# A change to a kernel

A Trainium2 kernel in raw Bass. Each change is traced through the code before it is run; then its result is given, and at the end why.

## The inputs

From the reference program:

~~~python
D_MODEL = 1024
BATCH = 1
SEQ = 256
DEPTH = 2
GMLP_GROUPS = 8
GMLP_GROUP_DIM = 64
GMLP_WIDTH = GMLP_GROUPS * GMLP_GROUP_DIM
CHUNK = 128
MLA_HEADS = 8
QK_NOPE_DIM = 64
QK_ROPE_DIM = 32
V_HEAD_DIM = 64
Q_LORA_RANK = 384
KV_LORA_RANK = 256
QK_HEAD_DIM = QK_NOPE_DIM + QK_ROPE_DIM
MLA_WIDTH = MLA_HEADS * V_HEAD_DIM
ROPE_THETA = 10000.0
Q_BLOCK = 128
IN_SPLITS = (
    GMLP_WIDTH,
    2 * GMLP_WIDTH,
    2 * GMLP_WIDTH + Q_LORA_RANK,
    2 * GMLP_WIDTH + Q_LORA_RANK + KV_LORA_RANK,
    2 * GMLP_WIDTH + Q_LORA_RANK + KV_LORA_RANK + QK_ROPE_DIM,
    2 * GMLP_WIDTH + Q_LORA_RANK + KV_LORA_RANK + QK_ROPE_DIM + D_MODEL,
)
IN_TOTAL = 2 * GMLP_WIDTH + Q_LORA_RANK + KV_LORA_RANK + QK_ROPE_DIM + 2 * D_MODEL
DENSE_FF = 2752
N_EXPERTS = 8
TOP_K = 2
EXPERT_FF = 3584
MOE_BLOCK = 128
N_DENSE = (DEPTH + 1) // 2
N_MOE = DEPTH // 2
EPS = 1e-6
kernel_name = "hybrid_gmlp_mla_moe_block"
_drawn_inputs = setup_inputs
def setup_inputs(seed: int = 0) -> dict:
    key = jax.random.key(seed)
    ks = iter(jax.random.split(key, 32))
    L, D = DEPTH, D_MODEL
    def nrm(shape, scale):
        return jax.random.normal(next(ks), shape, jnp.float32) * scale
    return {
        "x": nrm((BATCH, SEQ, D), 1.0),
        "c": nrm((BATCH, D), 1.0),
        "positions": jnp.broadcast_to(jnp.arange(SEQ, dtype=jnp.int32)[None, :], (BATCH, SEQ)),
        "ada_w": nrm((L, D, 6 * D), D ** -0.5),
        "ada_b": nrm((L, 6 * D), 0.02),
        "norm_mix_pre": 1.0 + nrm((L, D), 0.05),
        "norm_mix_post": 1.0 + nrm((L, D), 0.05),
        "norm_ffn_pre": 1.0 + nrm((L, D), 0.05),
        "norm_ffn_post": 1.0 + nrm((L, D), 0.05),
        "w_in": nrm((L, D, IN_TOTAL), D ** -0.5),
        "gmlp_ln_g": 1.0 + nrm((L, GMLP_WIDTH), 0.05),
        "gmlp_ln_b": nrm((L, GMLP_WIDTH), 0.02),
        "gmlp_ws": nrm((L, GMLP_GROUPS, CHUNK, CHUNK), CHUNK ** -0.5),
        "gmlp_bs": 1.0 + nrm((L, GMLP_GROUPS, CHUNK), 0.02),
        "mla_q_norm": 1.0 + nrm((L, Q_LORA_RANK), 0.05),
        "mla_w_uq": nrm((L, Q_LORA_RANK, MLA_HEADS * QK_HEAD_DIM), Q_LORA_RANK ** -0.5),
        "mla_kv_norm": 1.0 + nrm((L, KV_LORA_RANK), 0.05),
        "mla_w_ukv": nrm((L, KV_LORA_RANK, MLA_HEADS * (QK_NOPE_DIM + V_HEAD_DIM)), KV_LORA_RANK ** -0.5),
        "w_branch_a": nrm((L, GMLP_WIDTH, D), GMLP_WIDTH ** -0.5),
        "w_branch_b": nrm((L, MLA_WIDTH, D), MLA_WIDTH ** -0.5),
        "w_out": nrm((L, D, D), D ** -0.5),
        "ffn_w_gate": nrm((N_DENSE, D, DENSE_FF), D ** -0.5),
        "ffn_w_up": nrm((N_DENSE, D, DENSE_FF), D ** -0.5),
        "ffn_w_down": nrm((N_DENSE, DENSE_FF, D), DENSE_FF ** -0.5),
        "moe_router": nrm((N_MOE, D, N_EXPERTS), D ** -0.5),
        "moe_router_bias": nrm((N_MOE, N_EXPERTS), 0.01),
        "moe_w1": nrm((N_MOE, N_EXPERTS, D, EXPERT_FF), D ** -0.5),
        "moe_w3": nrm((N_MOE, N_EXPERTS, D, EXPERT_FF), D ** -0.5),
        "moe_w2": nrm((N_MOE, N_EXPERTS, EXPERT_FF, D), EXPERT_FF ** -0.5),
    }
def setup_inputs(seed=0):
    import zlib
    import numpy as np
    out = dict(_drawn_inputs(seed))
    spreads = {}
    factors = {'mla_q_norm': 5.888, 'gmlp_ln_b': 2.67}
    for name, (base, spread) in spreads.items():
        noise = np.random.default_rng([zlib.crc32(name.encode()), seed]).standard_normal(out[name].shape)
        drawn = base * np.exp(spread * noise) if base else spread * noise
        out[name] = __import__('jax').numpy.asarray(drawn.astype(out[name].dtype))
    for name, factor in factors.items():
        out[name] = (out[name] * factor).astype(out[name].dtype)
    return out
~~~

## The kernel

This version passes the check below. Parts that the changes do not touch are left out, as marked.

~~~python
from contextlib import ExitStack
import numpy as np
import concourse.bass as bass
from concourse import mybir
P = 128
D = 1024
SEQ = 256
T = SEQ // P
K = D // P
L = 2
GROUPS, GDIM = 8, 64
GW = GROUPS * GDIM
HEADS, NOPE, ROPE, VD = 8, 64, 32, 64
QKD = NOPE + ROPE
QR, KVR = 384, 256
QC, KC = QR // P, KVR // P
LATC = QC + KC
HALF = ROPE // 2
# ... lines 19 to 28 left out
ITEMS = EXPERTS + SPARE
CH = 2048
NRAW, NSPLIT = 7, 3
PER_ITEM = 6 * NG
# ... lines 33 to 38 stand in the diff
i32 = mybir.dt.int32
ALU = mybir.AluOpType
ACT = mybir.ActivationFunctionType
AX = mybir.AxisListType.X
SH_M, SC_M, G_M, SH_F, SC_F, G_F = range(6)
COL_C = 0
COL_ADA = COL_C + K
COL_NORM = COL_ADA + L * 6 * K
# ... lines 47 to 65 left out
def ffn_chunks():
    out = []
    for j in range(FG):
        out += [(f"fg{j}", "w_fg", (0, j), CH), (f"fu{j}", "w_fu", (0, j), CH)]
        if j:
            out.append((f"fd{j - 1}", "w_fd", (0, j - 1), CH))
    return out + [(f"fd{FG - 1}", "w_fd", (0, FG - 1), CH)]
WEIGHTS = mixer_chunks(0) + ffn_chunks() + mixer_chunks(1)
CHUNK = {name: s for s, (name, _, _, _) in enumerate(WEIGHTS)}
# ... lines 75 to 87 stand in the diff
        out.append(("w", s, 0))
    return out
STREAM = stream()
RAW_OF = {(kind, n, q): r for r, (kind, n, q) in enumerate(STREAM)}
# ... lines 92 to 106 stand in the diff
    if kind == "w2":
        c = 6 * (g + 1) + 4 + half
    else:
        c = 6 * g + (0 if kind == "w1" else 2) + half
# ... lines 111 to 123 left out
X_BANKS = [(0, 1, 2, 3)] * 4
# ... lines 125 to 131 left out
def build(nc, A, out):
    with ExitStack() as ctx:
        def sb(name, shape, dt=f32):
            return ctx.enter_context(nc.sbuf_tensor(name, shape, dt))
        def sem(name):
            return ctx.enter_context(nc.semaphore(name))
        raw = sb("raw", [P, NRAW, CH])
        hi = sb("hi", [P, NSPLIT, CH], f32r)
        lo = sb("lo", [P, NSPLIT, CH], f32r)
        x = sb("x_tok", [P, T, D])
        r2 = sb("r2", [P, T * D])
        r3 = sb("r3", [P, T * D])
        r4 = sb("r4", [P, 4 * 512])
        r5 = sb("r5", [P, T * HEADS * VD])
# ... lines 146 to 152 stand in the diff
        cact = sb("silu_c", [P, K])
        AB = sb("scale_shift", [P, 2 * L, 2, K])
        ident = sb("ident", [P, P])
        ones = sb("ones", [P, P])
        before = sb("before", [P, P])
# ... lines 158 to 161 left out
        cosT, sinT = (sb(n, [P, T, HALF]) for n in ("cos", "sin"))
# ... lines 163 to 183 left out
        ps = ctx.enter_context(nc.psum_tensor("ps", [P, 8, 512], f32))
# ... lines 185 to 188 left out
        hf = r3[:, 0:K * SEQ].rearrange("p (k s) -> p k s", k=K)
# ... lines 190 to 192 left out
        pT = r3[:, 0:4 * 512].rearrange("p (u s) -> p u s", u=4)
        lat = r4[:, 0:T * LATC * P].rearrange("p (t d) -> p t d", t=T)
        S = r4[:, :].rearrange("p (u s) -> p u s", u=4)
        v_tok = r5[:, :].rearrange("p (t d) -> p t d", t=T)
        qT = r6[0:QKD, 0:HEADS * SEQ].rearrange("p (h s) -> p h s", h=HEADS)
        kT = r6[0:QKD, HEADS * SEQ:2 * HEADS * SEQ].rearrange("p (h s) -> p h s", h=HEADS)
        ln_g, ln_b = r6[:, HEADS * SEQ:HEADS * SEQ + GW], r6[:, HEADS * SEQ + GW:HEADS * SEQ + 2 * GW]
        o_tok = r6[:, 0:T * GW].rearrange("p (t d) -> p t d", t=T)
# ... lines 201 to 207 stand in the diff
        slots_i, eidx_i = r4[:, 0:P].bitcast(i32), r4[:, P:P + EXPERTS].bitcast(i32)
        tok_i = r4[:, P + EXPERTS:P + EXPERTS + T].bitcast(i32)
        ang = r4[:, 2 * P:2 * P + T * HALF].rearrange("p (t d) -> p t d", t=T)
        hs = [(r2 if g == NG - 1 else r3)[:, at:at + GRP] for g in range(NG)
              for at in [0 if g == NG - 1 else 1024 + GRP * (g % 2)]]
        def col(at, n=1):
            return cols[:, at:at + n]
        consts_in, small_in = sem("consts_in"), sem("small_in")
        x_in = sem("x_in")
        raw_full = [sem(f"raw_full{i}") for i in range(NRAW)]
        hi_done = sem("hi_done")
        raw_done = sem("raw_done")
# ... lines 220 to 227 stand in the diff
        hf_ready, hth_ready, ht_ready = sem("hf_ready"), sem("hth_ready"), sem("ht_ready")
        lat_copied, vu_done, lat_ready, latT_full = (sem(n) for n in ("lat_copied", "vu_done", "lat_ready", "latT_full"))
        latTh_ready, latT_ready = sem("latTh_ready"), sem("latT_ready")
        attn_copied, qk_ready, k_full = sem("attn_copied"), sem("qk_ready"), sem("k_full")
        qT_full, kT_full, qT_copied, kT_copied = (sem(n) for n in ("qT_full", "kT_full", "qT_copied", "kT_copied"))
        vn_ready, z_full, uz_ready = sem("vn_ready"), sem("z_full"), sem("uz_ready")
        sc_full, s_ready, nmx_ready, p_ready = (sem(n) for n in ("sc_full", "s_ready", "nmx_ready", "p_ready"))
        pT_full, pT_copied, o_full, o_ready = (sem(n) for n in ("pT_full", "pT_copied", "o_full", "o_ready"))
        brT_full, brTh_ready, brT_ready = sem("brT_full"), sem("brTh_ready"), sem("brT_ready")
        sig_done, mg_done, mth_ready, mt_ready = (sem(n) for n in ("sig_done", "mg_done", "mth_ready", "mt_ready"))
        y_full, x_done, sum_ready = sem("y_full"), sem("x_done"), sem("sum_ready")
        silu_done, hb_done, hbh_ready, hb_ready = (sem(n) for n in ("silu_done", "hb_done", "hbh_ready", "hb_ready"))
        router_full, ex_in, ex_done, sel_ready, count_full, pos_ready, gates_ready, route_ready = (
            sem(n) for n in ("router_full", "ex_in", "ex_done", "sel_ready", "count_full", "pos_ready", "gates_ready",
                             "route_ready"))
        m_pos, m_gath, m_xf, m_xh, m_x = (sem(n) for n in ("m_pos", "m_gath", "m_xf", "m_xh", "m_x"))
        m_gt, m_gtc, m_silu, m_hb, m_t, m_hh, m_h = (sem(n) for n in ("m_gt", "m_gtc", "m_silu", "m_hb", "m_t", "m_hh", "m_h"))
        m_yc, m_sc, m_acc = sem("m_yc"), sem("m_sc"), sem("m_acc")
        xn_ready, xn_out, y_zero = sem("xn_ready"), sem("xn_out"), sem("y_zero")
        first_hot, idx_full, idx_ready = sem("first_hot"), sem("idx_full"), sem("idx_ready")
        rows_in, rows_out, y_in = sem("rows_in"), sem("rows_out"), sem("y_in")
        out_done = sem("out_done")
        v_step, v_loop, v_rows = sem("v_step"), sem("v_loop"), sem("v_rows")
        p_step = sem("p_step")
        block = ctx.enter_context(nc.Block())
# ... lines 253 to 269 stand in the diff
                    sp.wait_ge(raw_done, i * PER_ITEM + (NR + c - NRAW + 1))
                    e = expert - 1 if before_ else expert
                    src = A["moe_" + kind]
                    src = src[e, g, half] if isinstance(e, int) else \
                        src[bass.ds(e, 1), g, half, :, :].rearrange("e p n -> p (e n)")
                    slot = (NR + c) % NRAW
                    sp.dma_start(raw[:, slot, :], src).then_inc(raw_full[slot], 16)
# ... lines 277 to 280 left out
            sp.wait_ge(route_ready, 1)
# ... lines 282 to 287 left out
            for t in range(T):
                sp.wait_ge(x_done, 2 * L * T - T + 1 + t)
                sp.dma_start(out[0, t * P:(t + 1) * P, :], x[:, t, :]).then_inc(out_done, 16)
            sp.wait_ge(out_done, 16 * T)
        @block.gpsimd
        def _(pool):
            pool.dma_start(pos_i[:, :], A["positions"]).then_inc(small_in, 16)
            pool.dma_start(rb[:, :], A["router_bias"].to_broadcast([P, EXPERTS])).then_inc(small_in, 16)
            def load_ws(l):
                pool.dma_start(r7[:, :], A["ws"][l]).then_inc(ws_in, 16)
            def load_ln(l):
                pool.dma_start(ln_g, A["ln_g"][l:l + 1].to_broadcast([P, GW])).then_inc(ln_in, 16)
                pool.dma_start(ln_b, A["ln_b"][l:l + 1].to_broadcast([P, GW])).then_inc(ln_in, 16)
            def load_post(dst, name, l, s):
                pool.dma_start(dst[:, :], A[name][l:l + 1].to_broadcast([P, D])).then_inc(s, 16)
# ... lines 303 to 307 left out
            pool.memset(ident[:, :], 0.0).then_inc(p_step, 1)
            pool.memset(ones[:, :], 1.0).then_inc(p_step, 1)
# ... lines 310 to 322 left out
            pool.affine_select(out=ident[:, :], in_=ident[:, :], compare_op=ALU.not_equal, fill=1.0, base=0,
                               pattern=[[-1, P]], channel_multiplier=1).then_inc(pool_setup, 1)
            pool.affine_select(out=before[:, :], in_=before[:, :], compare_op=ALU.is_gt, fill=0.0, base=0,
                               pattern=[[1, P]], channel_multiplier=-1).then_inc(pool_setup, 1)
            pool.affine_select(out=mask[:, P:2 * P], in_=mask[:, P:2 * P], compare_op=ALU.is_ge, fill=NEG, base=0,
                               pattern=[[-1, P]], channel_multiplier=1).then_inc(pool_setup, 1)
            pool.affine_select(out=lt_mask[:, :, :], in_=lt_mask[:, :, :], compare_op=ALU.is_gt, fill=0.0, base=0,
                               pattern=[[1, EXPERTS], [-1, EXPERTS]], channel_multiplier=0).then_inc(pool_setup, 1)
            pool.tensor_copy(slots[:, :], slots_i).then_inc(pool_setup, 1)
            pool.tensor_copy(eidx[:, :], eidx_i).then_inc(pool_setup, 1)
            def link(ins):
                steps[0] += 1
                ins.then_inc(p_step, 1)
                pool.wait_ge(p_step, steps[0])
# ... lines 337 to 363 left out
            m.then_inc(ang_ready, 1)
            pool.wait_ge(raw_done, RAW_OF["ada", 1, 3])
# ... lines 366 to 380 left out
            pool.memset(r6[:, 0:T * D], 0.0).then_inc(y_zero, 1)
            pool.wait_ge(y_zero, 1)
            pool.dma_start(rows_y[0:SEQ].rearrange("(t p) d -> p t d", p=P), y_exp).then_inc(rows_out, 16)
# ... lines 384 to 386 left out
            for i in range(EXPERTS):
                if i + 1 < EXPERTS:
# ... lines 389 to 393 left out
                    pool.indirect_dma_start(out=rows_y, out_offset=bass.IndirectOffsetOnAxis(ap=sidx[:, i % 2:i % 2 + 1], axis=0),
                                            in_=r5[:, :], in_offset=None, compute_op=ALU.add).then_inc(rows_out, 16)
            pool.wait_ge(rows_out, 16 * EXPERTS)
            pool.dma_start(y_exp, rows_y[0:SEQ].rearrange("(t p) d -> p t d", p=P)).then_inc(y_in, 16)
        @block.scalar
        def _(act):
            done = [0]
            def hi_part(s):
                r = RAW_OF["w", s, 0]
                e = WEIGHTS[s][3]
                act.wait_ge(raw_full[r % NRAW], 16 * (r // NRAW + 1))
                if s >= NSPLIT:
                    act.wait_ge(used, s - NSPLIT + 1)
                act.activation(hi[:, s % NSPLIT, 0:e], raw[:, r % NRAW, 0:e], ACT.Copy).then_inc(hi_done, 1)
            def upto(name, ahead=2):
                while done[0] < min(CHUNK[name] + ahead + 1, NW):
                    hi_part(done[0])
                    done[0] += 1
            def need(name):
                act.wait_ge(used, CHUNK[name] + 1)
            def item_hi(i, lo_c, hi_c):
                for c in range(lo_c, hi_c):
                    slot, s = (NR + c) % NRAW, (NW + c) % NSPLIT
                    act.wait_ge(raw_full[slot], i * (16 * PER_ITEM // NRAW) + 16 * ((NR + c) // NRAW + 1))
                    act.wait_ge(used, i * PER_ITEM + (NW + c - NSPLIT + 1))
                    act.activation(hi[:, s, :], raw[:, slot, :], ACT.Copy).then_inc(hi_done, 1)
            roots, xs = [0], [0]
            def root(n, at=0):
                roots[0] += 1
                act.wait_ge(var_ready, roots[0])
                act.activation(rstd[:, at:at + n], ms[:, at:at + n], ACT.Sqrt).then_inc(rstd_ready, 1)
            def square(src, t, at):
                act.activation(scratch[:, t, :].rearrange("p (c s) -> p c s", c=2), src, ACT.Square, scale=D ** -0.5,
                               accum_out=ms[:, at:at + 1]).then_inc(sq_done, 1)
# ... lines 428 to 434 left out
            def y_norm(n, name):
                for t in range(T):
                    if t == 0:
                        act.wait_ge(y_full, n + 1)
                    else:
# ... lines 440 to 463 stand in the diff
                upto(f"m{l}.kr1")
                need(f"m{l}.kr1")
                for t in range(T):
                    bank = [6, 0][t]
                    act.activation(lat[:, t, QR:QR + KVR], ps[:, bank, 0:KVR], ACT.Copy)
                    act.activation(qk[:, t, HEADS, NOPE:QKD], ps[:, bank, KVR:KVR + ROPE], ACT.Copy).then_inc(lat_copied, 1)
                root(2 * T)
                upto(f"m{l}.v1")
# ... lines 472 to 474 left out
                for kk in range(LATC):
                    act.wait_ge(latT_full, 3 * l + kk // 2 + 1)
                    at = COL_QN + l * QC + kk if kk < QC else COL_KVN + l * KC + kk - QC
                    act.activation(bTh[:, kk, :], ps[:, [5, 6, 0][kk // 2], (kk % 2) * SEQ:(kk % 2 + 1) * SEQ],
                                   ACT.Identity, scale=col(at)).then_inc(latTh_ready, 1)
# ... lines 480 to 506 left out
                def exps(u):
                    heads, keys = (4, P) if u < 2 else (2, SEQ)
                    act.wait_ge(nmx_ready, 6 * l + UNIT_AT[u] + 1)
                    for h in range(heads):
                        m = act.activation(S[:, u % 4, h * keys:(h + 1) * keys], S[:, u % 4, h * keys:(h + 1) * keys],
                                           ACT.Exp, bias=nmx[:, u, h:h + 1], scale=QKD ** -0.5,
                                           accum_out=psum_p[:, u, h:h + 1])
# ... lines 514 to 561 left out
            def ffn():
                h_hi(1)
                for j in range(FG):
# ... lines 565 to 570 left out
                    for i in (2 * j, 2 * j + 1):
# ... lines 572 to 574 left out
                        act.activation(bTh[:, i % K, :], r4[:, (i % 4) * SEQ:(i % 4 + 1) * SEQ], ACT.Copy).then_inc(hbh_ready, 1)
# ... lines 576 to 587 left out
            def gather_hi(i, par, h):
                act.wait_ge(m_xf, i * 2 + h + 1)
                act.activation(hTh[:, 4 * h:4 * h + 4, par * P:(par + 1) * P],
                               r3[:, 512 * h:512 * h + 512].rearrange("p (k s) -> p k s", k=4), ACT.Copy).then_inc(m_xh, 1)
# ... lines 592 to 594 left out
            def copy_y(i, last):
                act.wait_ge(used, i * PER_ITEM + (NW + last + 1))
                act.activation(r5[:, :].rearrange("p (c s) -> p c s", c=2), ps[:, 4:6, :], ACT.Copy).then_inc(m_yc, 1)
            def weighted_y(i, par, last):
                act.wait_ge(used, i * PER_ITEM + (NW + last + 1))
# ... lines 600 to 602 left out
            def item(i, par, first, ahead):
# ... lines 604 to 612 left out
                for g in range(NG):
# ... lines 614 to 618 left out
                    act.wait_ge(used, i * PER_ITEM + (NW + c + 1))
                    act.activation(hs[g], ps[:, g % 2, :], ACT.Silu).then_inc(m_silu, 1)
# ... lines 621 to 624 left out
                    if g == 3 and not ahead:
                        act.wait_ge(m_gt, i - (EXPERTS - 2))
                        act.activation(r4[:, 512:512 + SEQ], ps[:, 7, 0:SEQ], ACT.Copy).then_inc(m_gtc, 1)
# ... lines 628 to 655 left out
        def _(dve):
            steps = [0]
            def link(ins):
                steps[0] += 1
# ... lines 660 to 710 stand in the diff
                dve.tensor_tensor(lo[:, s % NSPLIT, 0:e], raw[:, r % NRAW, 0:e], hi[:, s % NSPLIT, 0:e].bitcast(f32),
                                  ALU.subtract).then_inc(raw_done, 1)
            def upto(name, ahead=2):
                while done[0] < min(CHUNK[name] + ahead + 1, NW):
                    s = done[0]
                    for a, (_, _, at) in enumerate(ADA_AT, len(ADA_FIRST)):
                        if at <= s < at + 4:
                            ada_quarter(a, s - at)
                    lo_part(s)
                    for a, half, _, use in SUMS:
                        if use == s:
                            ada_use(a, half)
                    done[0] += 1
            roots = [0]
            def root(n):
# ... lines 726 to 728 left out
                dve.wait_ge(rstd_ready, roots[0])
            def mean_square(src, scratch, at, width):
                return dve.scalar_tensor_tensor(scratch, src, 1.0 / width, src, ALU.mult, ALU.mult, accum_out=ms[:, at:at + 1])
            def item_lo(i, lo_c, hi_c):
                for c in range(lo_c, hi_c):
                    slot, s = (NR + c) % NRAW, (NW + c) % NSPLIT
                    dve.wait_ge(hi_done, i * PER_ITEM + (NW + c + 1))
                    dve.tensor_tensor(lo[:, s, :], raw[:, slot, :], hi[:, s, :].bitcast(f32), ALU.subtract).then_inc(raw_done, 1)
            squares = [0]
            def inverse(at):
                squares[0] += 1
                dve.wait_ge(sq_done, squares[0])
                link(dve.tensor_scalar(ms[:, at:at + 1], ms[:, at:at + 1], EPS, None, ALU.add))
                dve.reciprocal(ms[:, at:at + 1], ms[:, at:at + 1]).then_inc(var_ready, 1)
# ... lines 743 to 764 stand in the diff
                    link(dve.tensor_tensor(y_sb[:, t, :].rearrange("p (c s) -> p c s", c=2), y[t],
                                           gate[:, :].rearrange("p (c s) -> p c s", c=2), ALU.mult))
                    if t and following:
                        dve.wait_ge(rstd_ready, roots[0])
                        inverse(T)
                        residual(n, t)
                        dve.wait_ge(rstd_ready, roots[0])
                        diagonal(0)
                        inverse(T + 1)
                        dve.wait_ge(rstd_ready, roots[0])
                        diagonal(1)
                    else:
                        dve.wait_ge(rstd_ready, roots[0])
                        residual(n, t)
            def residual(n, t):
                dve.scalar_tensor_tensor(x[:, t, :], y_sb[:, t, :], rstd[:, t:t + 1], x[:, t, :], ALU.mult, ALU.add).then_inc(x_done, 1)
                dve.wait_ge(x_done, T * n + t + 1)
# ... lines 782 to 803 stand in the diff
                    mean_square(lat[:, t, 0:QR], r6[:, t * QR:(t + 1) * QR], t, QR)
                for t in range(T):
                    m = mean_square(lat[:, t, QR:], r6[:, T * QR + t * KVR:T * QR + (t + 1) * KVR], T + t, KVR)
# ... lines 807 to 813 left out
                for kk in range(LATC):
                    dve.wait_ge(latTh_ready, LATC * l + min(kk - kk % 2 + 2, LATC))
                    at = COL_QN + l * QC + kk if kk < QC else COL_KVN + l * KC + kk - QC
                    dve.scalar_tensor_tensor(bTl[:, kk, :], ps[:, [5, 6, 0][kk // 2], (kk % 2) * SEQ:(kk % 2 + 1) * SEQ],
                                             col(at), bTh[:, kk, :].bitcast(f32), ALU.mult, ALU.subtract).then_inc(latT_ready, 1)
# ... lines 819 to 840 left out
                dve.wait_ge(rope_ready, 1)
# ... lines 842 to 868 left out
                def soft(u):
# ... lines 870 to 876 left out
                    dve.tensor_tensor(sv, ps[:, S_BANK[u], :].rearrange("p (h s) -> p h s", h=heads), mb, ALU.add).then_inc(s_ready, 1)
# ... lines 878 to 880 left out
                def scale_o(t):
                    dve.wait_ge(p_ready, 6 * l + (4, 6)[t])
                    if t == 0:
                        src, dst = psum_p[:, 0:2, 0:4], rinv[:, 0, :].rearrange("p (a b) -> p a b", a=2)
                    else:
                        src, dst = psum_p[:, 2:6, 0:2], rinv[:, 1, :].rearrange("p (a b) -> p a b", a=4)
# ... lines 887 to 984 left out
            def gates():
# ... lines 986 to 1055 left out
            def gathered_lo(i, par, h):
                dve.wait_ge(m_xh, i * 2 + h + 1)
                at = slice(par * P, (par + 1) * P)
                dve.tensor_tensor(hTl[:, 4 * h:4 * h + 4, at], r3[:, 512 * h:512 * h + 512].rearrange("p (k s) -> p k s", k=4),
                                  hTh[:, 4 * h:4 * h + 4, at].bitcast(f32), ALU.subtract).then_inc(m_x, 1)
            def hidden(i, g, first):
                a = hs[g]
                dve.wait_ge(m_silu, i * NG + g + 1)
                dve.wait_ge(used, i * PER_ITEM + (NW + spot("w3", g, 1, first) + 1))
                dve.tensor_tensor(a, a, ps[:, 2 + g % 2, :], ALU.mult).then_inc(m_hb, 1)
            def hidden_lo(i, g):
                dve.wait_ge(m_hh, i * NG + g + 1)
                dve.tensor_tensor(bTl[:, 0:4, 0:P], ps[:, 6, :].rearrange("p (c s) -> p c s", c=4),
                                  bTh[:, 0:4, 0:P].bitcast(f32), ALU.subtract).then_inc(m_h, 1)
            def add_y(i, q, bank=7):
# ... lines 1071 to 1076 left out
                dve.tensor_tensor(ya, ya, ps[:, bank, :], ALU.add).then_inc(m_acc, 1)
# ... lines 1078 to 1137 left out
                        item(i, 0, True, False)
                        drain(i)
            dve.memset(small[:, 1:2], 0.0).then_inc(sum_ready, 1)
# ... lines 1141 to 1168 stand in the diff
                return hi[:, s % NSPLIT, :], lo[:, s % NSPLIT, :]
            def finish(name, m):
# ... lines 1171 to 1177 stand in the diff
                    for k in range(K):
                        m = pe.matmul(ps[:, X_BANKS[n][k // 2], (k % 2) * SEQ + t * P:(k % 2) * SEQ + (t + 1) * P],
                                      x[:, t, k * P:(k + 1) * P], diag[:, t, :], start=True, stop=True)
                        if t == T - 1 and k % 2:
                            m.then_inc(xt_full, 1)
            def by_token(name, l, width, banks):
                for h in range(2):
                    wh, wl = chunk(f"m{l}.{name}{h}")
                    for t in range(T):
                        for kk in range(4):
                            k = 4 * h + kk
                            if name == "cq" and t == 0 and k % 2 == 0:
                                pe.wait_ge(ht_ready, 8 * l + k // 2 + 1)
                            w = slice(kk * width, (kk + 1) * width)
# ... lines 1192 to 1203 stand in the diff
                pe.wait_ge(lat_ready, l + 1)
                for kk in range(LATC):
                    for t in range(T):
                        m = pe.transpose(ps[:, [5, 6, 0][kk // 2], (kk % 2) * SEQ + t * P:(kk % 2) * SEQ + (t + 1) * P],
                                         lat[:, t, kk * P:(kk + 1) * P], ident[:, :])
# ... lines 1209 to 1294 left out
                def turn_branch(i):
                    t, src = i % T, (u_g, o_tok)[i // T]
# ... lines 1297 to 1301 left out
                def gate(name, m_):
# ... lines 1303 to 1373 left out
            def ffn():
# ... lines 1375 to 1388 left out
                for j in range(FG):
                    for half, name in enumerate((f"fg{j}", f"fu{j}")):
                        wh, wl = chunk(name)
                        for m_ in range(2):
# ... lines 1393 to 1395 left out
                            for k in range(K):
                                if i == 0 and half == 0 and k % 2 == 0:
                                    pe.wait_ge(ht_ready, 4 + k // 2 + 1)
                                w = slice(k * 2 * P + m_ * P, k * 2 * P + (m_ + 1) * P)
                                m = three(ps[:, i % 3, half * SEQ:(half + 1) * SEQ], wh[:, w], wl[:, w], hTh[:, k, :], hTl[:, k, :],
                                          k == 0, k == K - 1)
                        finish(name, m)
                    if j:
                        down(j - 1)
                down(FG - 1)
            mixer(0)
# ... lines 1407 to 1413 stand in the diff
                for t in range(T):
                    m = pe.matmul(ps[:, R_BANK[t], 0:EXPERTS], hf[:, k, t * P:(t + 1) * P],
                                  col(COL_WR + k * EXPERTS, EXPERTS), start=(k == 0), stop=(k == K - 1))
                    if k == K - 1:
# ... lines 1418 to 1444 left out
            def item(i, par, first, ahead):
                def part(c):
                    pe.wait_ge(raw_done, i * PER_ITEM + (NR + c + 1))
# ... lines 1448 to 1460 left out
                if first:
# ... lines 1462 to 1464 left out
                    if ahead:
                        pe.wait_ge(pos_ready, 1)
                        pe.wait_ge(ht_ready, 16)
# ... lines 1468 to 1508 left out
            def down(i, g, c0):
                pe.wait_ge(m_h, i * NG + g + 1)
                for half in range(2):
                    n = c0 + half
                    pe.wait_ge(raw_done, i * PER_ITEM + (NR + n + 1))
# ... lines 1514 to 1547 left out
def rows_of(w, kc, tiles=None):
    *lead, k, n = w.shape
    w = w.reshape(*lead, k // (kc * P), kc, P, n)
    return np.ascontiguousarray(np.swapaxes(w, -3, -2)).reshape(*lead, k // (kc * P), P, kc * n)
# ... lines 1552 to 1555 left out
def channels(v):
    return np.moveaxis(v.reshape(*v.shape[:-1], v.shape[-1] // P, P), -1, 0).reshape(P, -1)
def lay_out(i):
    w_in = i["w_in"]
    u, v, cq, kr, ga, gb = np.split(w_in, np.cumsum([GW, GW, QR, KVR + ROPE, D]), axis=-1)
    ukv = i["mla_w_ukv"].reshape(L, KVR, HEADS, NOPE + VD)
    ukv = np.concatenate([ukv[..., :NOPE].reshape(L, KVR, -1), ukv[..., NOPE:].reshape(L, KVR, -1)], -1)
    cut = (FT - 1) * P
# ... lines 1564 to 1570 stand in the diff
        channels(i["c"]), channels(i["ada_b"]),
        channels(np.stack([i["norm_mix_pre"], i["norm_ffn_pre"]], 1)),
        channels(i["mla_q_norm"]), channels(i["mla_kv_norm"]),
        i["gmlp_bs"].transpose(2, 0, 1).reshape(P, -1),
        i["moe_router"][0].reshape(K, P, EXPERTS).transpose(1, 0, 2).reshape(P, -1)], 1)
    return {
# ... lines 1577 to 1583 stand in the diff
        "w_fg": cols_of(wide(i["ffn_w_gate"]), 2 * P), "w_fu": cols_of(wide(i["ffn_w_up"]), 2 * P), "w_fd": rows_of(fd, 2),
        "moe_w1": up(i["moe_w1"]), "moe_w3": up(i["moe_w3"]),
        "moe_w2": rows_of(i["moe_w2"][0], 2).reshape(EXPERTS, NG, 2, P, CH),
# ... lines 1587 to 1600 left out
~~~

## The check

Each version is built for the chip and then run in the instruction-level simulator with its race detector on. The run must end, and the outputs must be finite and agree with the reference within bounds. A version can fail by a data race, a semaphore race, a deadlock, NaN or inf, wrong values, a read of memory that it has not written, or a refusal by the build. The simulator fills memory that was never written with NaN and refuses most reads of bytes that still belong to an earlier tile. The race detector takes semaphore waits and drains, with what follows from them, as order. Queue order serves between TensorE's matmuls and transposes, except in the row-tile case below; on another engine it does not order a compute instruction's write after an earlier compute instruction's read, whatever the distance. It also counts as data races, when nothing orders them, two engines on one PSUM bank and 32-partition quadrant, reads included; two matmuls from different row tiles of one tiling mode into one bank and quadrant; and two Pool instructions in which different Q7 cores both read or both write the same 16 partitions, the cores being counted from each operand's start partition. A wait on an engine's compute instruction covers its earlier compute instructions. Most reads of SBUF or PSUM bytes last written under another tensor's name are refused, padding included.

## Change 1, to the kernel above

~~~diff
--- before.py
+++ after.py
@@ -33,6 +33,7 @@
 EPS = 1e-6
 NEG = -1.0e30
 LAG_SUM, LAG_USE = 3, 6
+FIRST_W = 2
 SETUP = 10 + SPARE + HALF
 f32 = mybir.dt.float32
 f32r = mybir.dt.float32r
@@ -75,13 +76,17 @@
 NW = len(WEIGHTS)
 M0, F0, M1 = 0, len(mixer_chunks(0)), len(mixer_chunks(0)) + len(ffn_chunks())
 ADA_FIRST = [(0, SH_M), (0, SC_M)]
-ADA_AT = [(0, SH_F, M0 + 2), (0, SC_F, M0 + 13), (0, G_M, M0 + 18),
+ADA_AT = [(0, SH_F, M0 + 8), (0, SC_F, M0 + 13), (0, G_M, M0 + 18),
           (1, SH_M, F0), (1, SC_M, F0 + 6), (0, G_F, F0 + 12), (1, G_M, F0 + 21),
           (1, SH_F, M1), (1, SC_F, M1 + 13), (1, G_F, M1 + 18)]
 ADA = ADA_FIRST + [(l, v) for l, v, _ in ADA_AT]
 def stream():
-    out = [("ada", a, q) for a in range(len(ADA_FIRST)) for q in range(4)]
-    for s in range(NW):
+    out = []
+    for q in range(4):
+        if q >= 2:
+            out.append(("w", q - 2, 0))
+        out += [("ada", 0, q), ("ada", 1, q)]
+    for s in range(FIRST_W, NW):
         for a, (_, _, at) in enumerate(ADA_AT):
             if at <= s < at + 4:
                 out.append(("ada", len(ADA_FIRST) + a, s - at))
@@ -92,15 +97,11 @@
 NR = len(STREAM)
 def ada_sums():
     out = []
-    for a, (l, v, at) in enumerate(ADA_AT, len(ADA_FIRST)):
-        late = at in (M0 + 18, M1 + 18)
-        for half in range(2 if v in (G_M, G_F) else 1):
-            if late:
-                out.append((a, half, at + LAG_SUM + 2 * half, at + LAG_USE + 2 * half))
-            elif v == SC_F:
-                out.append((a, half, at + LAG_SUM - 1, at + LAG_USE - 1))
-            else:
-                out.append((a, half, at + LAG_SUM * (1 + half), at + LAG_USE + LAG_SUM * half))
+    for a, (_, v, at) in enumerate(ADA_AT, len(ADA_FIRST)):
+        if v in (G_M, G_F):
+            gap = 2 if at in (M0 + 18, M1 + 18) else LAG_SUM
+            for half in range(2):
+                out.append((a, half, at + LAG_SUM + gap * half, at + LAG_USE + gap * half))
     return out
 SUMS = ada_sums()
 def spot(kind, g, half=1, first=False):
@@ -146,7 +147,8 @@
         r6 = sb("r6", [P, 2 * HEADS * SEQ])
         r7 = sb("r7", [P, D])
         gate_m = sb("gate_m", [P, D])
-        acc = sb("ada_acc", [P, D])
+        cbc = sb("c_rows", [P, D])
+        av, gv = sb("ada_sums", [P, K]), sb("ada_gate", [P, K])
         hTh, hTl = (sb(n, [P, K, SEQ], f32r) for n in ("hT_hi", "hT_lo"))
         bTh, bTl = (sb(n, [P, K, SEQ], f32r) for n in ("bT_hi", "bT_lo"))
         cols = sb("cols", [P, COLS])
@@ -201,7 +203,8 @@
         merged = r6[:, HEADS * SEQ:2 * HEADS * SEQ].rearrange("p (k s) -> p k s", k=K)
         y_exp = r6[:, 0:T * D].rearrange("p (t d) -> p t d", t=T)
         xn = r6[:, T * D:2 * T * D].rearrange("p (t d) -> p t d", t=T)
-        x_rows = acc
+        x_rows = cbc
+        gdiag = r3[:, 0:D]
         ws = r7[:, :].rearrange("p (g t) -> p g t", g=GROUPS)
         gate_f = r7
         diag = r4[:, 4 * 512 - T * P:].rearrange("p (t s) -> p t s", t=T)
@@ -220,8 +223,8 @@
         used = sem("used")
         ws_in, ln_in, post_m_in, post_f_in = (sem(n) for n in ("ws_in", "ln_in", "post_m_in", "post_f_in"))
         pool_setup, ws_masked = sem("pool_setup"), sem("ws_masked")
-        cact_ready = sem("cact_ready")
-        ada_acc, ada_full, ada_used = sem("ada_acc"), sem("ada_full"), sem("ada_used")
+        cact_ready, cbc_in = sem("cact_ready"), sem("cbc_in")
+        gdiag_ready, ada_full, ada_used, sh_full = sem("gdiag_ready"), sem("ada_full"), sem("ada_used"), sem("sh_full")
         ang_ready, rope_ready = sem("ang_ready"), sem("rope_ready")
         var_ready, rstd_ready = sem("var_ready"), sem("rstd_ready")
         sq_done, diag_ready, xt_full = (sem(n) for n in ("sq_done", "diag_ready", "xt_full"))
@@ -253,17 +256,18 @@
         @block.sync
         def _(sp):
             sp.dma_start(cols[:, :], A["cols"]).then_inc(consts_in, 16)
+            sp.dma_start(cbc[:, :], A["c"].to_broadcast([P, D])).then_inc(cbc_in, 16)
             for r, (kind, n, q) in enumerate(STREAM):
                 if r >= NRAW:
                     sp.wait_ge(raw_done, r - NRAW + 1)
                 if kind == "ada":
                     l, v = ADA[n]
-                    src, e = A["w_ada"][l, v, q], CH
+                    src, e = (A["w_ada0"][q] if n == 0 else A["w_ada"][l, v, q]), CH
                 else:
                     _, t, (a, b), e = WEIGHTS[n]
                     src = A[t][a, b]
                 sp.dma_start(raw[:, r % NRAW, 0:e], src).then_inc(raw_full[r % NRAW], 16)
-                if r == NRAW - 2:
+                if r == 0:
                     sp.dma_start(x[:, :, :], A["x"].rearrange("b (t p) d -> p (b t) d", p=P)).then_inc(x_in, 16)
             def item_loads(i, chunks, expert):
                 for c, kind, g, half, before_ in chunks:
@@ -440,24 +444,31 @@
                         need(name)
                     square(ps[:, Y_BANK[n][t]:Y_BANK[n][t] + 2, :], t, t)
                     root(1, t)
-            def h_hi(n):
-                for b in range(4):
+            def h_hi(n, parts=range(4)):
+                for b in parts:
                     act.wait_ge(hf_ready, 4 * n + b + 1)
                     act.activation(hTh[:, 2 * b:2 * b + 2, :], hf[:, 2 * b:2 * b + 2, :], ACT.Copy).then_inc(hth_ready, 1)
             act.wait_ge(consts_in, 16)
             act.activation(cact[:, :], cols[:, COL_C:COL_C + K], ACT.Silu).then_inc(cact_ready, 1)
+            act.wait_ge(cbc_in, 16)
+            act.activation(cbc[:, :], cbc[:, :], ACT.Silu).then_inc(cact_ready, 1)
             act.wait_ge(p_step, 1)
             act.activation(warm[:, :], warm[:, :], ACT.Sqrt)
             act.wait_ge(x_in, 16)
             x_norm()
-            act.wait_ge(ang_ready, 1)
-            act.activation(cosT[:, :, :], cosT[:, :, :], ACT.Sin)
-            act.activation(sinT[:, :, :], sinT[:, :, :], ACT.Sin).then_inc(rope_ready, 1)
             def mixer(l):
                 if l == 0:
-                    upto("m0.cq0", 1)
-                h_hi(2 * l)
+                    upto("m0.cq0", 0)
+                    h_hi(0, (0, 1))
+                    upto("m0.cq1", 0)
+                    h_hi(0, (2, 3))
+                else:
+                    h_hi(2 * l)
                 upto(f"m{l}.cq1")
+                if l == 0:
+                    act.wait_ge(ang_ready, 1)
+                    act.activation(cosT[:, :, :], cosT[:, :, :], ACT.Sin)
+                    act.activation(sinT[:, :, :], sinT[:, :, :], ACT.Sin).then_inc(rope_ready, 1)
                 need(f"m{l}.cq1")
                 for t in range(T):
                     act.activation(lat[:, t, 0:QR], ps[:, 4 + t, 0:QR], ACT.Copy).then_inc(lat_copied, 1)
@@ -660,51 +671,56 @@
                 ins.then_inc(v_step, 1)
                 dve.wait_ge(v_step, steps[0])
             done, sums, gates = [0], [0], [0]
-            def acc_of(a):
-                return r5 if a == 1 else acc
             def ada_quarter(a, q):
                 l, v = ADA[a]
-                ac = acc_of(a)
                 r = RAW_OF["ada", a, q]
                 dve.wait_ge(raw_full[r % NRAW], 16 * (r // NRAW + 1))
-                if q == 0 and a > 1:
-                    dve.wait_ge(ada_full, sum(2 if ADA[b][1] in (G_M, G_F) else 1 for b in range(a)))
                 for kk in range(2):
                     w = raw[:, r % NRAW, kk * D:(kk + 1) * D]
-                    c = cact[:, 2 * q + kk:2 * q + kk + 1]
-                    if q == 0 and kk == 0:
-                        link(dve.tensor_scalar(ac[:, :], w, c, None, ALU.mult))
-                    else:
-                        m = dve.scalar_tensor_tensor(ac[:, :], w, c, ac[:, :], ALU.mult, ALU.add)
-                        if kk == 0:
-                            link(m)
+                    k = 2 * q + kk
+                    m = dve.scalar_tensor_tensor(w, w, 1.0, cbc[:, :], ALU.mult, ALU.mult, accum_out=av[:, k:k + 1])
                 m.then_inc(raw_done, 1)
                 dve.wait_ge(raw_done, r + 1)
-                if q == 3 and v in (G_M, G_F):
-                    for k in range(K):
-                        m = dve.scalar_tensor_tensor(ac[:, k * P:(k + 1) * P], ident[:, :], col(COL_ADA + (l * 6 + v) * K + k),
-                                                     ac[:, k * P:(k + 1) * P], ALU.mult, ALU.add)
-                    m.then_inc(ada_acc, 1)
-                    gates[0] += 1
-                    dve.wait_ge(ada_acc, gates[0])
+                if a == 1:
+                    ada_scale(l, v, 2 * q, 2)
+                elif q == 3:
+                    if v in (G_M, G_F):
+                        ada_gate(l, v)
+                    elif v in (SC_M, SC_F):
+                        ada_scale(l, v, 0, K)
+                    else:
+                        link(dve.tensor_tensor(AB[:, 2 * l + (v >= SH_F), 1, :], av[:, :], ada_bias(l, v), ALU.add))
+            def ada_bias(l, v):
+                at = COL_ADA + (l * 6 + v) * K
+                return cols[:, at:at + K]
+            def ada_scale(l, v, at, size):
+                n = 2 * l + (v >= SH_F)
+                what = AB[:, n, 0, at:at + size]
+                link(dve.tensor_tensor(what, av[:, at:at + size], ada_bias(l, v)[:, at:at + size], ALU.add))
+                norm = COL_NORM + n * K + at
+                link(dve.scalar_tensor_tensor(what, what, 1.0, cols[:, norm:norm + size], ALU.add, ALU.mult))
+            def ada_gate(l, v):
+                link(dve.tensor_tensor(gv[:, :], av[:, :], ada_bias(l, v), ALU.add))
+                if gates[0]:
+                    dve.wait_ge(ada_full, 2 * gates[0])
+                gates[0] += 1
+                dve.tensor_tensor(gdiag.rearrange("p (k s) -> p k s", k=K), ident[:, :].unsqueeze(1).to_broadcast([P, K, P]),
+                                  gv[:, :].unsqueeze(2).to_broadcast([P, K, P]), ALU.mult).then_inc(gdiag_ready, 1)
+            def ada_shift(q):
+                r = RAW_OF["ada", 0, q]
+                dve.wait_ge(sh_full, q + 1)
+                dve.tensor_tensor(AB[:, 0, 1, 2 * q:2 * q + 2], ps[:, 7 - q % 2, 2 * q:2 * q + 2], ada_bias(0, SH_M)[:, 2 * q:2 * q + 2],
+                                  ALU.add).then_inc(raw_done, 1)
+                dve.wait_ge(raw_done, r + 1)
             def ada_use(a, half):
                 l, v = ADA[a]
                 sums[0] += 1
                 dve.wait_ge(ada_full, sums[0])
-                n = 2 * l + (v >= SH_F)
-                if v in (G_M, G_F):
-                    gate, arrived = (gate_m, post_m_in) if v == G_M else (gate_f, post_f_in)
-                    dve.wait_ge(arrived, 16 * (l + 1))
-                    g = gate[:, half * 512:(half + 1) * 512]
-                    dve.tensor_tensor(g, ps[:, 7, :], g, ALU.mult).then_inc(ada_used, 1)
-                    dve.wait_ge(ada_used, sums[0])
-                    return
-                bias = cols[:, COL_ADA + (l * 6 + v) * K:COL_ADA + (l * 6 + v + 1) * K]
-                what = AB[:, n, 0 if v in (SC_M, SC_F) else 1, :]
-                dve.tensor_tensor(what, ps[:, 7, 0:K], bias, ALU.add).then_inc(ada_used, 1)
+                gate, arrived = (gate_m, post_m_in) if v == G_M else (gate_f, post_f_in)
+                dve.wait_ge(arrived, 16 * (l + 1))
+                g = gate[:, half * 512:(half + 1) * 512]
+                dve.tensor_tensor(g, ps[:, 7, :], g, ALU.mult).then_inc(ada_used, 1)
                 dve.wait_ge(ada_used, sums[0])
-                if v in (SC_M, SC_F):
-                    link(dve.scalar_tensor_tensor(what, what, 1.0, cols[:, COL_NORM + n * K:COL_NORM + (n + 1) * K], ALU.add, ALU.mult))
             def lo_part(s):
                 r, e = RAW_OF["w", s, 0], WEIGHTS[s][3]
                 dve.wait_ge(hi_done, s + 1)
@@ -743,22 +759,22 @@
                 roots[0] += 1
             def diagonal(t):
                 dve.tensor_scalar(diag[:, t, :], ident[:, :], rstd[:, T + t:T + t + 1], None, ALU.mult).then_inc(diag_ready, 1)
+            def h_full(n, b):
+                dve.wait_ge(xt_full, 4 * n + b + 1)
+                for k in (2 * b, 2 * b + 1):
+                    m = dve.tensor_scalar(hf[:, k, :], ps[:, X_BANKS[n][b], (k % 2) * SEQ:(k % 2 + 1) * SEQ],
+                                          AB[:, n, 0, k:k + 1], AB[:, n, 1, k:k + 1], ALU.mult, ALU.add)
+                m.then_inc(hf_ready, 1)
+            def h_rest(n, b):
+                dve.wait_ge(hth_ready, 4 * n + b + 1)
+                dve.tensor_tensor(hTl[:, 2 * b:2 * b + 2, :], hf[:, 2 * b:2 * b + 2, :],
+                                  hTh[:, 2 * b:2 * b + 2, :].bitcast(f32), ALU.subtract).then_inc(ht_ready, 1)
             def h_part(n):
-                def full(b):
-                    dve.wait_ge(xt_full, 4 * n + b + 1)
-                    for k in (2 * b, 2 * b + 1):
-                        m = dve.tensor_scalar(hf[:, k, :], ps[:, X_BANKS[n][b], (k % 2) * SEQ:(k % 2 + 1) * SEQ],
-                                              AB[:, n, 0, k:k + 1], AB[:, n, 1, k:k + 1], ALU.mult, ALU.add)
-                    m.then_inc(hf_ready, 1)
-                def rest(b):
-                    dve.wait_ge(hth_ready, 4 * n + b + 1)
-                    dve.tensor_tensor(hTl[:, 2 * b:2 * b + 2, :], hf[:, 2 * b:2 * b + 2, :],
-                                      hTh[:, 2 * b:2 * b + 2, :].bitcast(f32), ALU.subtract).then_inc(ht_ready, 1)
-                full(0)
+                h_full(n, 0)
                 for b in range(1, 4):
-                    full(b)
-                    rest(b - 1)
-                rest(3)
+                    h_full(n, b)
+                    h_rest(n, b - 1)
+                h_rest(n, 3)
             def post(n, y, gate, following):
                 for t in range(T):
                     inverse(t)
@@ -782,22 +798,33 @@
             def in_psum(n):
                 return [ps[:, b:b + 2, :] for b in Y_BANK[n]]
             dve.wait_ge(consts_in, 16)
-            dve.wait_ge(cact_ready, 1)
-            for q in range(4):
-                ada_quarter(0, q)
-            for q in range(4):
-                ada_quarter(1, q)
-                if q == 1:
-                    ada_use(0, 0)
-                    dve.wait_ge(pool_setup, 6)
-                    for t in range(T):
-                        inverse(T + t)
-                        dve.wait_ge(rstd_ready, roots[0])
-                        diagonal(t)
+            dve.wait_ge(cact_ready, 2)
+            ada_shift(0)
+            ada_quarter(1, 0)
+            dve.wait_ge(pool_setup, 6)
+            for t in range(T):
+                inverse(T + t)
+                dve.wait_ge(rstd_ready, roots[0])
+                diagonal(t)
+            ada_shift(1)
+            ada_quarter(1, 1)
+            h_full(0, 0)
+            h_full(0, 1)
             upto("m0.cq0", 0)
-            ada_use(1, 0)
+            h_rest(0, 0)
+            h_rest(0, 1)
+            ada_shift(2)
+            ada_quarter(1, 2)
+            h_full(0, 2)
+            upto("m0.cq1", 0)
+            h_rest(0, 2)
+            ada_shift(3)
+            ada_quarter(1, 3)
+            h_full(0, 3)
+            h_rest(0, 3)
             def mixer(l):
-                h_part(2 * l)
+                if l:
+                    h_part(2 * l)
                 upto(f"m{l}.kr1")
                 dve.wait_ge(lat_copied, 4 * l + 4)
                 for t in range(T):
@@ -1141,28 +1168,28 @@
             post(3, [y_exp[:, t, :].rearrange("p (c s) -> p c s", c=2) for t in range(T)], gate_f, False)
         @block.tensor
         def _(pe):
-            summed, gates = [0], [0]
+            gates = [0]
             def three(o, wh, wl, mh, ml, first, last):
                 pe.matmul(o, wh, mh, start=first, stop=False)
                 pe.matmul(o, wh, ml, start=False, stop=False)
                 return pe.matmul(o, wl, mh, start=False, stop=last)
-            def ada_sum(a, half):
-                l, v = ADA[a]
-                if v in (G_M, G_F):
-                    if half == 0:
-                        gates[0] += 1
-                    pe.wait_ge(ada_acc, gates[0])
-                else:
-                    pe.wait_ge(raw_done, RAW_OF["ada", a, 3] + 1)
-                if summed[0]:
-                    pe.wait_ge(ada_used, summed[0])
-                if v in (G_M, G_F):
-                    m = pe.matmul(ps[:, 7, :], ones[:, :], acc[:, half * 512:(half + 1) * 512], start=True, stop=True)
-                else:
-                    for k in range(K):
-                        m = pe.matmul(ps[:, 7, k:k + 1], (r5 if a == 1 else acc)[:, k * P:(k + 1) * P], ones[:, 0:1], start=True, stop=True)
-                m.then_inc(ada_full, 1)
-                summed[0] += 1
+            def ada_sum(half):
+                if half == 0:
+                    pe.wait_ge(gdiag_ready, gates[0] // 2 + 1)
+                if gates[0]:
+                    pe.wait_ge(ada_used, gates[0])
+                pe.matmul(ps[:, 7, :], ones[:, :], gdiag[:, half * 512:(half + 1) * 512], start=True, stop=True).then_inc(ada_full, 1)
+                gates[0] += 1
+            def shift_sum(q):
+                r = RAW_OF["ada", 0, q]
+                pe.wait_ge(raw_full[r % NRAW], 16 * (r // NRAW + 1))
+                if q >= 2:
+                    pe.wait_ge(raw_done, RAW_OF["ada", 0, q - 2] + 1)
+                for kk in range(2):
+                    for i in range(K):
+                        m = pe.matmul(ps[:, 7 - q % 2, 2 * q + kk:2 * q + kk + 1], raw[:, r % NRAW, i * 2 * P + kk * P:i * 2 * P + (kk + 1) * P],
+                                      cact[:, i:i + 1], start=(i == 0), stop=(i == K - 1))
+                m.then_inc(sh_full, 1)
             def chunk(name):
                 s = CHUNK[name]
                 pe.wait_ge(raw_done, RAW_OF["w", s, 0] + 1)
@@ -1171,7 +1198,7 @@
                 m.then_inc(used, 1)
                 for a, half, after, _ in SUMS:
                     if after == CHUNK[name]:
-                        ada_sum(a, half)
+                        ada_sum(half)
             def h_turn(n):
                 for t in range(T):
                     pe.wait_ge(diag_ready, T * n + t + 1)
@@ -1192,12 +1219,16 @@
                             m = three(ps[:, banks[t], 0:width], hTh[:, k, t * P:(t + 1) * P], hTl[:, k, t * P:(t + 1) * P],
                                       wh[:, w], wl[:, w], k == 0, k == K - 1)
                     finish(f"m{l}.{name}{h}", m)
+                    if name == "cq" and l == 0 and h == 0:
+                        shift_sum(3)
             pe.wait_ge(pool_setup, 6)
-            ada_sum(0, 0)
+            pe.wait_ge(cact_ready, 1)
+            shift_sum(0)
+            shift_sum(1)
             def mixer(l):
                 h_turn(2 * l)
                 if l == 0:
-                    ada_sum(1, 0)
+                    shift_sum(2)
                 by_token("cq", l, QR, (4, 5))
                 by_token("kr", l, KVR + ROPE, (6, 0))
                 by_token("v", l, GW, (1, 2))
@@ -1407,7 +1438,7 @@
             ffn()
             mixer(1)
             h_turn(3)
-            pe.wait_ge(ada_used, summed[0])
+            pe.wait_ge(ada_used, gates[0])
             for k in range(K):
                 if k % 2 == 0:
                     pe.wait_ge(hf_ready, 12 + k // 2 + 1)
@@ -1564,7 +1595,9 @@
     wide = lambda w: np.concatenate([w[..., :cut], w[..., -P:]], -1)
     w_fd = i["ffn_w_down"]
     fd = np.concatenate([w_fd[:, :cut], w_fd[:, -P:]], 1)
-    w_ada = i["ada_w"].reshape(L, 4, 2, P, 6, D).transpose(0, 4, 1, 3, 2, 5).reshape(L, 6, 4, P, CH)
+    w_ada = i["ada_w"].reshape(L, D, 6, D).transpose(0, 2, 3, 1).reshape(L, 6, 4, 2, P, D).transpose(0, 1, 2, 4, 3, 5)
+    w_ada = np.ascontiguousarray(w_ada).reshape(L, 6, 4, P, CH)
+    w_ada0 = i["ada_w"][0, :, SH_M * D:(SH_M + 1) * D].reshape(K, P, 4, 2 * P).transpose(2, 1, 0, 3).reshape(4, P, CH)
     up = lambda w: np.ascontiguousarray(
         w[0].reshape(EXPERTS, 2, 4, P, NG, GRP).transpose(0, 4, 1, 3, 2, 5)).reshape(EXPERTS, NG, 2, P, CH)
     pack = np.concatenate([
@@ -1577,7 +1610,7 @@
         "x": i["x"], "cols": pack, "positions": i["positions"][0].reshape(T, P).T, "router_bias": i["moe_router_bias"],
         "ln_g": i["gmlp_ln_g"], "ln_b": i["gmlp_ln_b"], "post_m": i["norm_mix_post"], "post_f": i["norm_ffn_post"],
         "ws": i["gmlp_ws"].transpose(0, 3, 1, 2).reshape(L, P, GROUPS * P),
-        "w_ada": w_ada, "w_cq": rows_of(cq, 4), "w_kr": rows_of(kr, 4), "w_v": rows_of(v, 4), "w_u": rows_of(u, 4),
+        "w_ada": w_ada, "w_ada0": w_ada0, "c": i["c"].reshape(1, D), "w_cq": rows_of(cq, 4), "w_kr": rows_of(kr, 4), "w_v": rows_of(v, 4), "w_u": rows_of(u, 4),
         "w_uq": cols_of(i["mla_w_uq"], QR), "w_ukv": rows_of(ukv, KC),
         "w_ga": cols_of(ga, 2 * P), "w_gb": cols_of(gb, 2 * P),
         "w_ab": cols_of(np.concatenate([i["w_branch_a"], i["w_branch_b"]], 1), 2 * P), "w_o": rows_of(i["w_out"], 2),
~~~

### Trace

1. Hunks in order.
 - `FIRST_W = 2`.
 - SH_F of layer 0 moves from M0+2 to M0+8. `stream` interleaves the first two ada matrices with w0 and w1.
 - `ada_sums` keeps only the gates.
 - `acc` becomes `cbc`, with new `av` and `gv`. `x_rows` aliases `cbc`, and `gdiag` is `r3[:, 0:D]`.
 - Semaphores `cbc_in`, `gdiag_ready` and `sh_full` are new; `ada_acc` goes.
 - SP loads `cbc` and `w_ada0`, and x is issued at r == 0.
 - ACT splits `h_hi`, applies Silu to `cbc`, and moves the sines.
 - DVE replaces the accumulators by row dots with `accum_out`; `h_part` is split and the prologue rewritten.
 - PE gets `shift_sum` into banks 7 and 6, and a gate-only `ada_sum` in bank 7.
 - The host lays out `w_ada`, `w_ada0` and `c`.

2. Stream order against DVE order. The loop gives r0 ada0q0, r1 ada1q0, r2 ada0q1, r3 ada1q1, r4 w0, r5 ada0q2, r6 ada1q2, r7 w1, r8 ada0q3, r9 ada1q3, then s = 2 on. DVE increments `raw_done` by shift0 (1), quarter(1,0) (2), shift1 (3), quarter(1,1) (4), `upto("m0.cq0", 0)` (5), shift2 (6), quarter (7), `upto("m0.cq1", 0)` (8), shift3 (9), quarter (10). Each value equals r+1. For s ≥ 2 both `stream` and DVE's `upto` put the ada quarter before the chunk. NR does not change.

3. Is a raw slot overwritten while PE reads it? `shift_sum` reads `raw[:, r % NRAW]`. DVE's `ada_shift` waits `sh_full` q+1 before the instruction that increments `raw_done`, and SP waits for that. For r7 in slot 0, SP waits `raw_done` 1, which is after shift_sum(0). The path is closed. In a quarter, the first of two instructions carries no increment, but the second does, and a wait on it covers the first. The in-place output `w` and SP's next load are thus ordered.

4. Deadlock in the prologue.
 - PE runs shift_sum 0 and 1 on r0 and r2, whose loads need no wait, then `h_turn(0)`, which needs diag 1 and 2.
 - DVE needs `sh_full` 1, then `rstd_ready` from ACT's `x_norm`, then `sh_full` 2, already issued before h_turn.
 - h_full(0,0) and (0,1) need `xt_full` 1 and 2.
 - `lo_part(0)` needs `hi_done` 1: ACT does hi_part(0) before any `h_hi`, on r4.
 - h_rest 0 and 1 need ACT's `h_hi(0, (0, 1))`, fed by `hf_ready` 2.
 - shift2 needs PE after h_turn, on r5. h_full(0,2) follows. `lo_part(1)` needs hi_part(1) on r7, which needs `raw_done` 1.
 - h_rest(0,2) needs `hf_ready` 3.
 - shift3 needs shift_sum(3) after chunk cq0, and cq0 waits `raw_done` 5 and `ht_ready` 1 and 2 only, since h = 0 has k = 0..3. That much is available. r8 needs `raw_done` 2.
 - cq1 waits `raw_done` 8 and `ht_ready` 3 and 4, both produced. The cycle suspected around shift3 does not exist.

5. PSUM banks. Bank is `7 - q % 2`. shift_sum(2) rewrites bank 7 after `raw_done` 1, which is ada_shift(0)'s read; shift_sum(3) rewrites bank 6 after `raw_done` 3, which is ada_shift(1)'s. While DVE reads bank 7 for q = 0, PE writes bank 6 and then 0..3. cq uses banks 4 and 5. kr writes bank 6 only after cq1, whose k = 6 step waits `ht_ready` 4, and h_rest(0,3) follows ada_shift(3). The two columns per call are consecutive groups; `start` clears bits, not data, as the Trainium skill states under PSUM, so column 2q survives the group in 2q+1.

6. Values of the shift. `w_ada0` is (4, P, K, 256): for q, partition p and block i it holds input row 128i+p and outputs 256q onwards. The stationary slice `i*2*P + kk*P` gives output channel (2q+kk)·128+m on partition m, times `cact[:, i]`. Bias columns 2q..2q+1 match.

7. Values of the dots. The transposes give (L, 6, 4, P, 2, D), so partition p of half kk holds every input weight of output (2q+kk)·128+p, and `cbc` holds silu(c) in every row. `av[:, k]` is the right channel. `ada_scale` adds the bias, then (what + 1)·norm with n·K+at: as before. SH_F lands in AB row 2l+1, index 1, and SH_M of layer 1 in row 2.

8. DVE hazards on small tiles. `av` is written, then `dve.wait_ge(raw_done, r + 1)` precedes its reads. Every reader of `av` is linked before the next quarter. `gv` is read by the `gdiag` instruction, and the next `gv` write is unlinked from that read directly; but `ada_use` of that gate waits `ada_full`, which PE raises after waiting `gdiag_ready`. First gate: use at M0+24 and 26; next gate write at F0+15. Ordered.

9. `cact_ready` has two ACT increments in order; PE waits 1 and DVE waits 2. `cbc` is loaded, waited on by `cbc_in`, and written in place by Silu. `ada_bias` reads `cols` after `consts_in`. `ident` is read after `pool_setup` 6. `cbc` as `x_rows` is one tensor, and its last dot is at M1+21, before the MoE.

10. Sines. `ang` lies in r4 256..287, inside `lat` (0..1279). ACT still waits `ang_ready` before its own `lat` copies. DVE waits `rope_ready` after lat work that does not feed the sines. Pool's printed wait for `RAW_OF["ada", 1, 3]` becomes 9, which DVE reaches without any Pool work after `ang_ready` in the printed lines.

11. `gdiag` in r3, shared with `hf` and `pT`. At M0 the write comes in the quarter before lo_part(21), after `hi_done` 21, thus after `used` 18. `h_rest` has waited for ACT's reads of `hf`. `pT` is read by PE in left-out lines, as is the chunk order. w_ab needs both branches whole, so attention should be over when its chunks run; by widths the chunks count 11 up to ukv, then ga, gb and ab fill about 11..22. The left-out views could put a gate or `u_g` in r3; that cannot be settled here. In the FFN the gates are at F0+15 and F0+24; the printed FFN lines use r4 and bTh, with `hf(1)` already consumed.

12. Gate sums. Sum 0 follows chunk 21, and the quarter of s = 21 comes before lo_part(21), which PE awaits. Sum 1 follows chunk 23 and waits `ada_used` 1, issued after lo_part(24), which needs only `used` 22. No cycle. Matmul with `ones` sums each column of the diagonal: gate value k·128+p in every row, matching `gate[:, half * 512...]`. `hf(3)` is written after `ada_use` has waited for the last read of `gdiag`.

13. Legality. `ada_shift` reads one PSUM and one SBUF operand; `gdiag` uses broadcast 3-D views in SBUF; the shift matmul is fp32 on both sides, N = 1. Space grows by 64 bytes per partition; the total cannot be formed.

14. Weighing. Order, banks, layouts and counts close on printed lines. The riskiest new access is `gdiag` over r3: PE's reading is closed by `ada_full` and `gdiag_ready`, while freedom from `pT` and hidden views rests on left-out lines. If a fault exists, it would be a data race or wrong values there. The forecast is a pass.

Verdict before the run: it passes the check (chance of passing: 71 in 100).

### Result

The version passed the check. It also gave the right result on a Trainium2 chip.

## Why change 1 passed

A near version failed with a data race:

~~~text
RaceCondition: Single-core race (core 0)
WRITE(r4) without proper synchronization with prior op READ(r4) which is Pool instruction #43, but this WRITE is only synchronized with Pool instructions through #42.
Prior Instruction I-962 :  PL TensorCopy out=[dt.float32@slot_vals_set:[[8, 128], [4, 2]]] in=[dt.int32@r4_set+136:[[2048, 128], [1, 2]]] 
Current Instruction I-1138 : ACT Activation wait:S[used]>=2 out=[dt.float32@r4_set:[[2048, 128], [1, 384]]] in=[dt.float32@ps_set+2048:[[4096, 128], [1, 384]], 0, 1, 0] func=ActivationFunctionType.Copy  update:S[lat_copied]++1
~~~

From that version to this one:

~~~diff
--- before.py
+++ after.py
@@ -466,12 +466,12 @@
                     h_hi(2 * l)
                 upto(f"m{l}.cq1")
-                need(f"m{l}.cq1")
-                for t in range(T):
-                    act.activation(lat[:, t, 0:QR], ps[:, 4 + t, 0:QR], ACT.Copy).then_inc(lat_copied, 1)
-                upto(f"m{l}.kr1")
                 if l == 0:
                     act.wait_ge(ang_ready, 1)
                     act.activation(cosT[:, :, :], cosT[:, :, :], ACT.Sin)
                     act.activation(sinT[:, :, :], sinT[:, :, :], ACT.Sin).then_inc(rope_ready, 1)
+                need(f"m{l}.cq1")
+                for t in range(T):
+                    act.activation(lat[:, t, 0:QR], ps[:, 4 + t, 0:QR], ACT.Copy).then_inc(lat_copied, 1)
+                upto(f"m{l}.kr1")
                 need(f"m{l}.kr1")
                 for t in range(T):
~~~

The place most easily broken is r4, where `ang`, the Pool's integer scratch and `lat` share bytes. `tok_i` begins at `r4[:, P + EXPERTS:...]`, column 136, and `lat` is `r4[:, 0:T * LATC * P]`. ACT's copy of `ps[:, 4 + t, 0:QR]` into `lat[:, t, 0:QR]` for t = 0 covers columns 0..383 and therefore overwrites scratch that the Pool reads.

What keeps it right is that `act.wait_ge(ang_ready, 1)` and the two Sin activations stand before those copies. The wait covers the Pool instruction carrying `m.then_inc(ang_ready, 1)` and its earlier ones.

In the near version the copies came first. The message shows it: Pool TensorCopy I-962 reads `r4_set+136`; ACT I-1138, a 384-column Copy that raises `lat_copied`, writes r4 from column 0 and is synchronized with Pool only through #42, while the read is #43. Nothing on that path waited for the later Pool instruction. The differing lines only move `need(f"m{l}.cq1")`, the copies and `upto(f"m{l}.kr1")` after the `ang_ready` wait.

The rule, that a semaphore wait on an engine's compute instruction covers its earlier compute instructions and that a write unordered with another engine's earlier read of the same bytes races, is the checker's, and the message applies it. The version also ran correctly on a chip; the near version there: not run.

The trace in hindsight. The forecast was right. Step 10 decided it: ACT waits `ang_ready` before its `lat` copies; it named `ang` at 256..287 but not the read at column 136, which the same wait covers. Step 8 recounts right: `(0, G_M, M0 + 18)` puts the first gate write at M0+21 and its uses at M0+24 and 26, and `(0, G_F, F0 + 12)` puts the next gate write at F0+15. Step 11 rested on left-out lines and widths for `gdiag` over r3; the pass settles that doubt for the checker. Step 10 relied on printed Pool lines only.

To carry over. When a change moves an engine's wait past copies into a buffer that aliases another engine's setup scratch, check that each first overwrite still follows a wait covering the last scratch read.
